# A change to a kernel

A Trainium2 kernel in raw Bass. Each change is traced through the code before it is run; then its result is given, and at the end why.

## The inputs

From the reference program:

~~~python
D_MODEL = 1024
BATCH = 1
SEQ = 1024
DEPTH = 2
DEC_BATCH = 8
DEC_SEQ = 8
PAST_LEN = 8192
PAGE_SIZE = 128
N_EVEN = (DEPTH + 1) // 2
N_ODD = DEPTH // 2
RET_HEADS = 4
RET_DK = D_MODEL // 16
RET_DV = D_MODEL // 8
RET_KEY = RET_HEADS * RET_DK
RET_VALUE = RET_HEADS * RET_DV
RET_CHUNK = 128
ROPE_BASE = 10000.0
LRU_WIDTH = D_MODEL // 2
LRU_BLOCKS = 8
LRU_BLOCK = LRU_WIDTH // LRU_BLOCKS
CONV_W = 4
LRU_C = 8.0
GLA_HEADS = 4
GLA_KEY = D_MODEL // 2
GLA_VALUE = D_MODEL
GLA_DK = GLA_KEY // GLA_HEADS
GLA_DV = GLA_VALUE // GLA_HEADS
GLA_RANK = 16
GLA_TAU = 16.0
GLA_CHUNK = 64
D_FF = 4 * D_MODEL
EPS = 1e-6
EVEN_IN = 2 * RET_KEY + 2 * RET_VALUE + 2 * LRU_WIDTH
EVEN_SPLITS = (RET_KEY, 2 * RET_KEY, 2 * RET_KEY + RET_VALUE, 2 * RET_KEY + 2 * RET_VALUE,
               2 * RET_KEY + 2 * RET_VALUE + LRU_WIDTH)
EVEN_MIX = RET_VALUE + LRU_WIDTH
ODD_IN = 2 * GLA_KEY + 2 * GLA_VALUE + GLA_RANK
kernel_name = 'hybrid_retention_rglru_gla_decode_step'
~~~

The reference program's inputs, by name, type and shape:

~~~text
x_prompt: float32 [1, 1024, 1024]
x_sample: float32 [8, 8, 1024]
state_ret: float32 [1, 8, 4, 64, 128]
state_lru: float32 [1, 8, 512]
state_conv: float32 [1, 8, 3, 512]
state_gla: float32 [1, 8, 4, 128, 256]
norm_mix: float32 [2, 1024]
norm_mlp: float32 [2, 1024]
norm_final: float32 [1024]
w_in_even: float32 [1, 1024, 2560]
w_out_even: float32 [1, 1024, 1024]
conv_w: float32 [1, 4, 512]
conv_b: float32 [1, 512]
lru_w_a: float32 [1, 8, 64, 64]
lru_b_a: float32 [1, 512]
lru_w_i: float32 [1, 8, 64, 64]
lru_b_i: float32 [1, 512]
lru_lambda: float32 [1, 512]
w_in_odd: float32 [1, 1024, 3088]
gla_w_gate2: float32 [1, 16, 512]
gla_b_gate: float32 [1, 512]
gla_norm: float32 [1, 256]
w_out_odd: float32 [1, 1024, 1024]
w_up: float32 [2, 1024, 4096]
w_down: float32 [2, 4096, 1024]
~~~

## The kernel

This version passes the check below. Parts that the changes do not touch are left out, as marked.

~~~python
from contextlib import ExitStack
import numpy as np
import concourse.bass as bass
from concourse import mybir
ALU = mybir.AluOpType
ACT = mybir.ActivationFunctionType
AX = mybir.AxisListType
F32 = mybir.dt.float32
F32R = mybir.dt.float32r
U32 = mybir.dt.uint32
P = 128
D = 1024
KT = D // P
SEQ = 1024
NS, LS = 8, 8
TS = NS * LS
# ... lines 17 to 22 left out
CHUNKS = [(c * CH, CH) for c in range(SEQ // CH)] + [(SEQ, TS)]
LAST = len(CHUNKS) - 1
RH, RDK, RDV = 4, 64, 128
# ... lines 26 to 67 left out
def second(n):
# ... lines 69 to 73 left out
def ms_bank(r, g):
    return MS_BANK[g] if r else 6
# ... lines 76 to 90 left out
G_OH = G_MASKS + TS + SLEVELS * TS // 2
G_RS = G_OH + NS
# ... lines 93 to 136 left out
def norm_bank(g, h):
    return 6 if (g, h) == (2, RH - 1) else NORM_BANK[h]
# ... lines 139 to 170 left out
def odd_schedule():
# ... lines 172 to 175 left out
    first = [part for turn in range(3) for part in prepare(0, turn)]
# ... lines 177 to 179 left out
    for h in range(GH):
        fill = fillers(h)
        for p, c in enumerate(ORDER):
# ... lines 183 to 205 left out
            if c == LAST:
# ... lines 207 to 236 left out
def build(nc, xT, ws, prm_in, csa, csg, cs_in, wla, wli, wg2_in, st_ret, st_lru, st_conv, st_gla,
          yT, retp_o, rets_o, lru_o, conv_o, glap_o, glas_o, x_spill):
    ctx = ExitStack()
    with ctx:
        def sb(name, shape, dt=F32):
            return ctx.enter_context(nc.sbuf_tensor(name, shape, dt))
        def freed(name, shape, dt=F32):
            with nc.sbuf_tensor(name, shape, dt) as t:
                return t
        def sem(name):
            return ctx.enter_context(nc.semaphore(name))
        X = sb("X", [P, 8, T])
        RA0 = freed("RA0", [P, 2, 8, T], F32R)
        GA = freed("GA", [P, 16, T])
        RA1 = sb("RA1", [P, 2, 8, T], F32R)
        EB = freed("EB", [P, 16, T])
        RB = sb("RB", [P, 2, 8, T], F32R)
        WR = sb("WR", [P, 2, 1024])
        WH = sb("WH", [P, 2, 1024], F32R)
        WL = sb("WL", [P, 2, 1024], F32R)
        WS = freed("WS", [P, 2, 768], F32R)
        CST = sb("CST", [P, 1536])
# ... lines 259 to 264 stand in the diff
        RAW = freed("RAW", [P, 4, T])
        SMALL = sb("SMALL", [P, N_SMALL + T])
        EV = OD = SMALL[:, 0:N_SMALL]
        TR = SMALL[:, N_SMALL:N_SMALL + T]
        LW = TR[:, 0:1024].rearrange("p (w f n) -> p w f n", w=2, f=4)
# ... lines 270 to 278 left out
        KM = [w.rearrange("p (b d) -> p b d", b=2) for w in (EV[0:TS, 2648:3160], EV[0:TS, 768:1280])]
        SM = EV[:, 1024:1368]
        MIXED = [4, 5, 6, 7, 0, 1, 2, 3]
        PS = ctx.enter_context(nc.psum_tensor("PS", [P, 8, 512], F32))
# ... lines 283 to 308 left out
        consts_set = sem("consts_set")
# ... lines 310 to 325 left out
        gl_high, gl_ready, x0_ready, gn_sum = sem("gl_high"), sem("gl_ready"), sem("x0_ready"), sem("gn_sum")
# ... lines 327 to 331 left out
        gn_sq, gn_ms, gn_log, gn_rs, gn_done = sem("gn_sq"), sem("gn_ms"), sem("gn_log"), sem("gn_rs"), sem("gn_done")
# ... lines 333 to 349 left out
        def bank_free(n, g, o, two, after_two):
            if two and o == 1:
                return 6 * n + g + 1
            if second(n - 1) or apart(n) or apart(n - 1):
                return 6 * n - 12 + 2 * (g + 1)
            return 6 * n - 6 + (4 + g if after_two else 2 * (g + 1))
        def bank(n, g):
# ... lines 357 to 360 left out
            return 3 + g if second(n) or apart(n) else g
# ... lines 362 to 365 left out
        NB = EB[:, 0:2, :].rearrange("p a t -> p (a t)")[:, 0:RH * 384].rearrange("p (h n) -> p h n", h=RH)
# ... lines 367 to 372 left out
        gKM = GA[0:TS, 6, 0:NS * GDK].rearrange("p (b d) -> p b d", b=NS)
# ... lines 374 to 383 left out
        GDEC = OD[:, 2944:2960]
        gRT = [OD[:, 2560:2944], OD[:, 3072:3456]]
        rounded = RA1[:, :, :, :].rearrange("p a t n -> p (a t n)")[0:96, 7 * T + at[0]:]
        GLH, WGH = rounded[:, 0:T], rounded[:, T:T + GH * GDK]
# ... lines 388 to 393 stand in the diff
        gSP = lambda h: X[:, 2 * h, :]
        gB = lambda h: X[:, 2 * h + 1, :]
        RING = [3 * t + g for t in range(8) for g in range(3) if (t, g) not in ((6, 2), (7, 2))]
        def odd_dst(u, g):
# ... lines 398 to 415 left out
        def state(c, i=0, j=0):
            return {6: 14, 7: 15, LAST: 6 + 2 * i + j}.get(c, c)
# ... lines 418 to 428 left out
        def update(h, c, pair=0):
            return (2 * PAIRS + 4) * h + {6: 10, 7: 11, LAST: 6 + pair}.get(c, c)
# ... lines 431 to 444 left out
        def last_square(m, size):
            return SQ2[:, 416 * (m % 2):416 * (m % 2) + size]
        block = ctx.enter_context(nc.Block())
        @block.sync
        def _(sp):
# ... lines 450 to 457 left out
            sp.dma_start(CST[:, 0:N_CSA], csa).then_inc(csa_loaded, 16)
# ... lines 459 to 481 left out
        def _(pool):
            def parts(n, half, slot, first):
                pool.wait_ge(w_loaded[slot], 16 * half + 16)
                pool.wait_ge(gemm_done, 6 * n - 6)
                for q in range(QW):
                    nc.gpsimd.tensor_tensor(WH[:, slot, QC * q:QC * (q + 1)], WR[:, slot, QC * q:QC * (q + 1)],
                                            ZERO[:, 0:1].to_broadcast([P, QC]), ALU.add).then_inc(w_high, 1)
                for q in range(QW):
                    pool.wait_ge(w_high, QW * n + q + 1)
                    nc.gpsimd.tensor_tensor(WL[:, slot, QC * q:QC * (q + 1)], WR[:, slot, QC * q:QC * (q + 1)],
                                            WH[:, slot, QC * q:QC * (q + 1)].bitcast(F32), ALU.subtract).then_inc(w_split, 1)
            def low_part(n, slot):
                pool.wait_ge(w_high, QW * (n + 1))
                for q in range(QW):
                    nc.gpsimd.tensor_tensor(WL[:, slot, QC * q:QC * (q + 1)], WR[:, slot, QC * q:QC * (q + 1)],
                                            WH[:, slot, QC * q:QC * (q + 1)].bitcast(F32), ALU.subtract).then_inc(w_split, 1)
            def blocks(n, slot, sig):
# ... lines 499 to 506 left out
                nc.gpsimd.tensor_tensor(a22, a21, a22, ALU.add).then_inc(w_comb, 1)
                pool.wait_ge(w_comb, 4 * sig + 1)
                nc.gpsimd.tensor_tensor(a21, a11, a21, ALU.subtract).then_inc(w_comb, 1)
                pool.wait_ge(w_comb, 4 * sig + 2)
                nc.gpsimd.tensor_tensor(a11, a22, a11, ALU.subtract).then_inc(w_comb, 1)
                pool.wait_ge(w_comb, 4 * sig + 3)
                nc.gpsimd.tensor_tensor(a12, a12, a11, ALU.subtract).then_inc(w_comb, 1)
# ... lines 514 to 553 left out
            for j in range(4):
                n = N_STEPS - 4 + j
                pool.wait_ge(w_loaded[n % 2], 16 * (n // 2) + 16)
                nc.gpsimd.tensor_tensor(RB[:, 0, j, 0:1024], WR[:, n % 2, :], ZERO[:, 0:1].to_broadcast([P, 1024]),
                                        ALU.add).then_inc(w_high, QW)
                pool.wait_ge(w_high, QW * (n + 1))
                nc.gpsimd.tensor_tensor(RB[:, 1, j, 0:1024], WR[:, n % 2, :], RB[:, 0, j, 0:1024].bitcast(F32),
                                        ALU.subtract).then_inc(w_split, QW)
        @block.tensor
        def _(pe):
            def mm(out, lhsT, rhs, start, stop):
                return nc.tensor.matmul(out, lhsT, rhs, start=start, stop=stop, skip_group_check=True)
            def group(n, slot, g, src, tiles, w0, o=0, two=False, after_two=False, signal=2, part=None):
# ... lines 567 to 570 left out
                if not second(n) and not early(n, g) and part != 1:
# ... lines 572 to 574 left out
                for j, k in enumerate(tiles):
# ... lines 576 to 578 left out
                    mm(out, wh, hi, j == 0 and part != 1, False)
                    mm(out, wh, lo, False, False)
                    last = mm(out, wl, hi, False, j == len(tiles) - 1 and part != 0)
# ... lines 582 to 588 left out
            def first_step(n, src, f, norm=None, after_two=False, order=range(KT), between=None):
                slot = n % 2
                pe.wait_ge(w_split, QW * (n + 1))
                for at, k in enumerate(order):
# ... lines 593 to 596 left out
                    for g, (s, size) in enumerate(GROUPS):
# ... lines 598 to 607 left out
                        mm(out, wh, hi, at == 0, False)
                        mm(out, wh, lo, False, False)
                        last = mm(out, wl, hi, False, at == KT - 1)
                        if at == KT - 1:
                            last.then_inc(gemm_done, 2)
                if norm is not None:
                    rms(norm)
            def rms_group(g, r):
                s, size = GROUPS[g]
                nc.tensor.matmul(PS[:, ms_bank(r, g), 0:size], ONES[:, :], RS[:, s:s + size],
                                 start=True, stop=True).then_inc(ms_done, 1)
            def rms(r):
                pe.wait_ge(consts_set, 2)
                pe.wait_ge(square_used, 7 * (r + 1))
                rms_group(0, r)
                if r:
                    rms_group(1, r)
# ... lines 625 to 627 left out
            def up_step(n, slot, j, free):
                pe.wait_ge(w_split, QW * (n + 1))
                for g, (s, size) in enumerate(GROUPS):
# ... lines 631 to 637 left out
                    for k in range(KT):
                        wh, wl = WH[:, slot, k * P:(k + 1) * P], WL[:, slot, k * P:(k + 1) * P]
                        hi, lo = RB[:, 0, k, s:s + size], RB[:, 1, k, s:s + size]
                        mm(out, wh, hi, k == 0, False)
                        mm(out, wh, lo, False, False)
                        last = mm(out, wl, hi, False, k == KT - 1)
                    last.then_inc(gemm_done, 2)
            def down_blocks(n, slot, j, layer, sig, made):
# ... lines 646 to 651 left out
                for name, slot_b, bank0, fresh in PRODUCTS:
# ... lines 653 to 674 left out
                    for half in range(2):
                        cols = slice(BN * half, BN * (half + 1))
                        out = PS[:, bank0 + half, 0:BN]
                        for k in range(2):
                            rows = slice(P * k, P * (k + 1))
                            hi, lo = BS[:, slot_b, 0, k, cols], BS[:, slot_b, 1, k, cols]
                            mm(out, wh[:, rows], hi, fresh and k == 0, False)
                            mm(out, wh[:, rows], lo, False, False)
                            last = mm(out, wl[:, rows], hi, False, k == 1)
# ... lines 684 to 687 left out
            def down_last(n, slot, j, layer):
                for o in range(2):
                    for g, (s, size) in enumerate(GROUPS):
# ... lines 691 to 699 left out
                        for q, k in enumerate(KORD):
                            cols = slice((4 * o + q) * P, (4 * o + q + 1) * P)
                            wh, wl = WH[:, slot, cols], WL[:, slot, cols]
                            hi, lo = H7[:, k, s:s + size], RAWR[:, k, s:s + size]
                            mm(out, wh, hi, q == 0, False)
                            mm(out, wh, lo, False, False)
                            last = mm(out, wl, hi, False, q == FCH - 1)
# ... lines 707 to 728 left out
            def last_down(n0):
                pe.wait_ge(a_low, 8)
                for g, (s, size) in enumerate(ENDS):
                    for m in range(KT):
# ... lines 733 to 742 left out
                        for i, k in enumerate(KORD):
                            at = (4 * (m % 2) + i) * P
                            wh, wl = RB[:, 0, m // 2, at:at + P], RB[:, 1, m // 2, at:at + P]
                            hi, lo = H7[:, k, s:s + size], RAWR[:, k, s:s + size]
                            mm(out, wh, hi, i == 0, False)
                            mm(out, wh, lo, False, False)
                            last = mm(out, wl, hi, False, i == FCH - 1)
# ... lines 750 to 753 left out
            def last_rms(g):
                s, size = ENDS[g]
                pe.wait_ge(square_used, 7 * 4 + 7 * (g + 1) - g // 2)
                if g:
                    pe.wait_ge(rs_log, 3 * 4 + g)
                if g < 2:
                    nc.tensor.matmul(PS[:, 7, 0:size], ONES[:, :], RS[:, s:s + size],
                                     start=True, stop=True).then_inc(ms_done, 1)
                else:
                    nc.tensor.matmul(PS[:, 7, 0:size], ONES[:, :], RS[:, s:s + size], start=True, stop=False,
                                     skip_group_check=True)
                    pe.wait_ge(square_ready, 8 * 4 + KT * 3)
                    nc.tensor.matmul(PS[:, 7, 0:size], ONES[:, :], last_square(KT - 1, size), start=False, stop=True,
                                     skip_group_check=True).then_inc(ms_done, 1)
            def head_sum(item):
                g, h = item[1:]
                size = GROUPS[g][1]
                if h == 0:
                    pe.wait_ge(rn_sq, g + 1)
                    pe.wait_ge(kv_copied, 2 * before("RA", item))
                if h == 2:
                    pe.wait_ge(sc_masked, before("RA", item))
                if h == 3 and g < 2:
                    pe.wait_ge(s_updated, states_before(item))
                nc.tensor.matmul(PS[:, norm_bank(g, h), 0:size], ONES[:, :], NB[:, h, 0:size],
                                 start=True, stop=True).then_inc(rn_ms, 1)
            ident = CST[:, A_ID:A_ID + P]
            for item in even:
                kind = item[0]
                if kind in "GS":
                    u = item[1]
                    if u == 0:
                        pe.wait_ge(consts_set, 1)
                        for _ in range(16):
                            nc.tensor.matmul(PS[:, 7, 0:P], ONES[:, :], ONES[:, :], start=True, stop=True)
                        first_step(0, RA0, 0)
                    else:
                        if len(item) == 4:
                            half = range(KT // 2 * item[3], KT // 2 * (item[3] + 1))
                            group(u, u % 2, item[2], RA0, half, half[0], part=item[3])
                            continue
                        for g in (range(3) if kind == "G" else [item[2]]):
# ... lines 796 to 819 left out
                elif kind == "RA":
# ... lines 821 to 833 left out
                    if before("RCU", item):
                        pe.wait_ge(s_updated, state(LAST, PAIRS - 1, 0) + 1)
# ... lines 836 to 843 left out
                    for j in range(2):
                        out = PS[0:n, 5, 2 * n * j:2 * n * (j + 1)].rearrange("p (h t) -> p h t", h=2)
                        last = mm(out, KN[:, j, s:s + n], X[:, 2 * j:2 * j + 2, s:s + n], j == 0, j == 1)
# ... lines 847 to 889 left out
                elif kind == "RCU":
# ... lines 891 to 896 left out
                    else:
                        pe.wait_ge(s_updated, state(LAST, i, j) - RH + 1)
# ... lines 899 to 936 left out
            for item in odd:
# ... lines 938 to 964 left out
                elif kind == "A":
# ... lines 966 to 976 left out
                    if c == 7:
                        pe.wait_ge(gs_updated, update(h, LAST, PAIRS - 1) + 1)
# ... lines 979 to 987 left out
                elif kind == "A2":
                    h, c = item[1:]
                    score(h, c, range(SPLIT) if c < LAST else range(SLEVELS)).then_inc(gsc_done, 1)
                elif kind == "B":
# ... lines 992 to 1001 left out
                    if c == LAST:
                        for v in range(2):
                            mm(PS[:, 6, 128 * v:128 * v + TS], kvt[0:TS, 128 * (v + 1):128 * (v + 2)], gSCS[0:TS, :],
# ... lines 1005 to 1009 left out
                    if c:
                        for v in range(2):
                            mm(PS[:, 6, 128 * v:128 * (v + 1)], gST[:, 128 * v:128 * (v + 1)], gQD[e % 2][:, loc:loc + n],
                               v == 0, False)
                    for v in range(2):
                        last = mm(PS[:, 6, 128 * v:128 * (v + 1)], kvt[:, 128 * (v + 1):128 * (v + 2)], gSC[k % 2],
# ... lines 1016 to 1021 left out
                    mm(PS[:, 7, 0:256], kvt[:, 0:128], kvt[:, 128:384], True, True).then_inc(gu_done, 1)
                elif kind == "CO":
# ... lines 1024 to 1027 left out
                    for b in (2 * i, 2 * i + 1):
                        loc = SEQ - GROUPS[2][0] + LS * b
                        for v in range(2):
                            last = mm(PS[:, 6, 128 * v + LS * b:128 * v + LS * (b + 1)],
# ... lines 1032 to 1035 left out
                elif kind == "CU":
                    h, i = item[1:]
                    kvt = gKVT[place(h, LAST) % 2]
# ... lines 1039 to 1041 left out
                    if i == 1:
                        pe.wait_ge(gkv_copied, place(h, LAST) + 2)
                    else:
                        pe.wait_ge(gs_updated, update(h, LAST, max(i - 1, 0)))
                    for j in range(2):
                        last = mm(PS[:, CU_BANK[i], 256 * j:256 * (j + 1)], gKM[:, 2 * i + j, :], kvt[0:TS, 128:384], j == 0, j == 1)
                    last.then_inc(gu_done, 1)
                elif kind == "GNM":
                    h, g = item[1:]
                    size = GROUPS[g][1]
# ... lines 1052 to 1058 stand in the diff
                for v in range(2):
                    last = nc.tensor.matmul(PS[:, 7, 0:320], ONES[:, :], gSQ[:, 384 * v:384 * v + 320], start=v == 0, stop=v == 1)
                last.then_inc(gn_ms, 1)
            for m in range(N_OUT):
                n = B_ODD_OUT + m
                if m == 0:
                    first_step(n, RA1, 4, between=last_head_sum)
                else:
                    step(n, n % 2, RA1)
# ... lines 1068 to 1070 left out
        def _(act):
            count = [0]
            def link(ins):
                count[0] += 1
                ins.then_inc(act_step, 1)
                act.wait_ge(act_step, count[0])
# ... lines 1077 to 1088 left out
                A(dst[:, 0, k, :], X[:, k, :], ACT.Copy, scale=scale).then_inc(h_high, counts)
            def square(r, k, SQ):
                if k > 1:
                    act.wait_ge(square_used, 7 * r + k - 1)
                A(RS[:, :] if k == 0 else SQ, X[:, k, :], ACT.Square).then_inc(square_ready, 1)
            def rstd(r):
                other(ACT.Ln)
                act.wait_ge(consts_set, 2)
                for g, (s, size) in enumerate(GROUPS):
                    act.wait_ge(ms_done, 3 * r + g + 1)
                    A(RS[:, s:s + size], PS[:, ms_bank(r, g), 0:size], ACT.Ln, bias=EPST[:, 0:1], scale=1.0 / D).then_inc(rs_log, 1)
                logs()
                act.wait_ge(rs_log, 3 * (r + 1))
                for g in range(3):
                    A(RS[:, grp(g)], RS[:, grp(g)], ACT.Exp, scale=-0.5).then_inc(rs_ready, 1)
# ... lines 1104 to 1215 left out
            def last_log(g):
# ... lines 1217 to 1219 left out
                A(RS[:, end(g)], PS[:, 7, 0:size], ACT.Ln, bias=EPST[:, 0:1], scale=1.0 / D).then_inc(rs_log, 1)
            def last_exp(g):
                logs()
                act.wait_ge(rs_log, 3 * 4 + g + 1)
                A(RS[:, end(g)], RS[:, end(g)], ACT.Exp, scale=-0.5).then_inc(rs_ready, 1)
# ... lines 1225 to 1244 left out
            def first_square(k):
                A(RS[:, :] if k == 0 else EB[:, 8 + k, :], X[:, k, :], ACT.Square).then_inc(square_ready, 1)
# ... lines 1247 to 1257 left out
            A(LV[:, 2, :], LV[:, 1, :], ACT.Ln, bias=EPST[:, 1:2]).then_inc(lam_act, 1)
            for item in even:
# ... lines 1260 to 1333 left out
                elif kind == "RN1":
# ... lines 1335 to 1340 left out
                    A(NB[:, :, 0:size], X[:, 0:4, s:s + size], ACT.Square).then_inc(rn_sq, 1)
# ... lines 1342 to 1348 left out
                elif kind == "RN2":
# ... lines 1350 to 1352 left out
                    A(NB, NB, ACT.Exp, scale=-0.5).then_inc(rn_rs, 1)
# ... lines 1354 to 1365 left out
                elif kind == "RT":
                    logs()
                    act.wait_ge(rn_log, RH * 3)
                    for h in range(RH):
                        A(NB[:, h, 0:320], NB[:, h, 0:320], ACT.Exp, scale=-0.5).then_inc(rn_rs, 1)
# ... lines 1371 to 1383 left out
            act.dma_start(CST[:, 0:N_CSG], csg).then_inc(csg_loaded, 16)
# ... lines 1385 to 1388 left out
            for item in odd:
# ... lines 1390 to 1397 left out
                elif kind == "SPA":
# ... lines 1399 to 1404 left out
                    A(gB(h)[:, cols], gB(h)[:, cols], ACT.Ln, bias=EPST[:, 1:2]).then_inc(lg_soft, 1)
# ... lines 1406 to 1456 left out
                elif (kind == "B" and item[2] < LAST) or (kind == "CO" and item[2] == PAIRS - 1):
# ... lines 1458 to 1464 left out
                    if c == 6:
                        act.wait_ge(gs_updated, update(h, LAST, PAIRS - 1) + 1)
# ... lines 1467 to 1475 left out
                elif kind == "GNM":
# ... lines 1477 to 1479 left out
                    act.wait_ge(gn_ms, 3 * h + g + 1)
                    A(gSQ[:, 0:size], PS[:, 7, 0:size], ACT.Ln, bias=EPST[:, 0:1], scale=1.0 / GDV).then_inc(gn_log, 1)
                    logs()
                    act.wait_ge(gn_log, 3 * h + g + 1)
                    A(gSQ[:, 0:size], gSQ[:, 0:size], ACT.Exp, scale=-0.5).then_inc(gn_rs, 1)
# ... lines 1485 to 1491 left out
                elif kind in ("MIX", "MH"):
                    k = item[1]
                    if k == 0:
                        act.wait_ge(gsc_done, len(PLACES))
                        act.wait_ge(gkv_turned, len(PLACES))
                        act.wait_ge(gu_done, update(GH - 1, LAST, PAIRS - 1) + 1)
# ... lines 1498 to 1521 left out
        def _(dve):
# ... lines 1523 to 1529 left out
            def link(ins):
                step(ins)
                settle()
            def low(f, k, dst, gain, at=None, counts=1):
                dve.wait_ge(h_high, 8 * f + (k if at is None else at) + 1)
                hi = dst[:, 0, k, :].bitcast(F32)
                if gain is None:
                    V.tensor_tensor(dst[:, 1, k, :], X[:, k, :], hi, ALU.subtract).then_inc(h_low, 1)
                else:
                    V.scalar_tensor_tensor(dst[:, 1, k, :], X[:, k, :], prm(C_NORM + 8 * gain + k), hi,
                                           ALU.mult, ALU.subtract).then_inc(h_low, counts)
            def add_square(r, k, SQ):
# ... lines 1542 to 1546 left out
                V.tensor_tensor(RS[:, :], RS[:, :], SQ, ALU.add).then_inc(square_used, 1)
            def project(n, g, dst, norm):
# ... lines 1549 to 1551 left out
                V.tensor_tensor(dst, PS[:, bank(n, g), 0:size], RS[:, s:s + size], ALU.mult).then_inc(psum_free, 2)
            def outputs(n0, turn, f, gain, norm, at):
                for m in range(N_OUT):
                    dve.wait_ge(xr_loaded[m], 16 * (turn + 1))
                    for g, (s, size) in enumerate(GROUPS):
                        dve.wait_ge(gemm_done, 6 * (n0 + m) + 2 * (g + 1))
                        V.tensor_tensor(X[:, m, s:s + size], PS[:, bank(n0 + m, g), 0:size], EB[:, at(m), s:s + size],
                                        ALU.add).then_inc(psum_free, 2)
# ... lines 1560 to 1564 left out
            def mlp(n0, layer, f, gain, norm):
# ... lines 1566 to 1572 left out
                def combine(made, q):
                    made = made + 4 * q
                    first, second = RAW[:, 2 * q, :], RAW[:, 2 * q + 1, :]
# ... lines 1576 to 1581 left out
                    lower(slice(5, 7), pair_of(second)).then_inc(bs_low, 1)
                    dve.wait_ge(bs_low, made + 2)
                    V.tensor_tensor(b11, b12, b11, ALU.subtract).then_inc(bs_t, 1)
                    dve.wait_ge(bs_t, made + 1)
                    V.tensor_tensor(b12, b22, b12, ALU.subtract).then_inc(bs_t, 1)
                    dve.wait_ge(bs_t, made + 2)
                    V.tensor_tensor(b22, b22, b11, ALU.subtract).then_inc(bs_t, 1)
                    dve.wait_ge(bs_t, made + 3)
                    V.tensor_tensor(b21, b21, b22, ALU.subtract).then_inc(bs_t, 1)
                    dve.wait_ge(bs_high, made + 3)
                    lower(slice(1, 3), pair_of(first)).then_inc(bs_low, 1)
                    dve.wait_ge(bs_high, made + 4)
                    lower(slice(3, 5), pair_of(second)).then_inc(bs_low, 1)
                    dve.wait_ge(bs_low, made + 4)
                def block_low(k):
                    dve.wait_ge(a_high, 4 * layer + k + 1)
                    V.tensor_tensor(RAWR[:, k, :], RAW[:, k, :], H7[:, k, :].bitcast(F32), ALU.subtract).then_inc(a_low, 1)
# ... lines 1599 to 1633 left out
                def down(n, j):
                    for o in range(2):
                        for g, (s, size) in enumerate(GROUPS):
                            dve.wait_ge(gemm_done, 6 * n + 3 * o + g + 1)
                            x = X[:, 2 * j + o, s:s + size]
                            V.tensor_tensor(x, PS[:, LAST_BANK[o][g], 0:size], x, ALU.add).then_inc(psum_free, 1)
# ... lines 1640 to 1682 left out
            def end_s16(j):
                step(V.tensor_tensor(X[:, 2 * j, HT:T], X[:, 2 * j, HT:T], S16[:, j, :], ALU.add))
                both = pair_of(X[:, 2 * j + 1, :])
                step(V.tensor_tensor(both, both, S16[:, j, :].unsqueeze(1).to_broadcast([P, 2, HT]), ALU.add))
                settle()
            def last_add(g, m):
# ... lines 1689 to 1692 left out
                V.tensor_tensor(RS[:, end(g)], RS[:, end(g)], SQ2[:, 416 * (m % 2):416 * (m % 2) + size],
                                ALU.add).then_inc(square_used, 1)
            def scale_out(g, k):
                dve.wait_ge(rs_ready, 3 * 4 + g + 1)
                V.scalar_tensor_tensor(X[:, k, end(g)], X[:, k, end(g)], prm(C_NORM + 32 + k), RS[:, end(g)],
                                       ALU.mult, ALU.mult).then_inc(y_ready, 1)
            OUT_AT = [(0, 0, 0, 0, 0), (0, 2, 4, 6, 8), (0, 0, 1, 2, 3)]
            def last_down(n0):
                for g, (s, size) in enumerate(ENDS):
                    for m in range(KT):
# ... lines 1703 to 1709 left out
                        V.tensor_tensor(X[:, m, end(g)], PS[:, END_BANK[q % 7], 0:size], X[:, m, end(g)],
                                        ALU.add).then_inc(psum_free, 1)
# ... lines 1712 to 1719 left out
                        scale_out(g - 1, k)
                dve.wait_ge(rs_ready, 3 * 4 + 3)
                for k0, k1 in ((0, 3), (3, KT - 1)):
                    dve.wait_ge(y_scaled, k1)
# ... lines 1724 to 1730 stand in the diff
            def first_add(k):
                dve.wait_ge(square_ready, k + 1)
                if k > 1:
                    dve.wait_ge(square_used, k - 1)
                V.tensor_tensor(RS[:, :], RS[:, :], EB[:, 8 + k, :], ALU.add).then_inc(square_used, 1)
            dve.wait_ge(w_high, QW)
            V.tensor_tensor(WL[:, 0, :], WR[:, 0, :], WH[:, 0, :].bitcast(F32), ALU.subtract).then_inc(w_split, QW)
            for g in range(3):
                dve.wait_ge(h0_high, g + 1)
                V.scalar_tensor_tensor(RA0[:, 1, 0, grp(g)], X[:, 0, grp(g)], prm(C_NORM), RA0[:, 0, 0, grp(g)].bitcast(F32),
                                       ALU.mult, ALU.subtract).then_inc(h0_low, 1)
# ... lines 1742 to 1745 left out
            V.tensor_tensor(WL[:, 1, :], WR[:, 1, :], WH[:, 1, :].bitcast(F32), ALU.subtract).then_inc(w_split, QW)
            for k in range(1, KT):
                first_add(k)
            def decay_rates():
                dve.wait_ge(lam_act, 1)
                lam, e, logw = PRM[:, C_LAM:C_LAM + LT], LV[:, 1, :], LV[:, 2, :]
                link(V.tensor_scalar(LV[:, 3, :], e, 1.0, None, ALU.add))
                link(V.tensor_scalar(LV[:, 3, :], LV[:, 3, :], -1.0, None, ALU.add))
                link(V.tensor_scalar(LV[:, 4, :], LV[:, 3, :], 0.0, None, ALU.is_equal))
                link(V.tensor_tensor(LV[:, 3, :], LV[:, 3, :], LV[:, 4, :], ALU.add))
                link(V.reciprocal(LV[:, 5, :], LV[:, 3, :]))
                link(V.tensor_tensor(LV[:, 6, :], logw, e, ALU.mult))
                link(V.tensor_tensor(LV[:, 6, :], LV[:, 6, :], LV[:, 5, :], ALU.mult))
                link(V.tensor_tensor(LV[:, 4, :], LV[:, 4, :], e, ALU.mult))
                link(V.tensor_tensor(LV[:, 6, :], LV[:, 6, :], LV[:, 4, :], ALU.add))
                link(V.tensor_scalar(LV[:, 7, :], lam, -1.0, 0.0, ALU.mult, ALU.max))
                link(V.tensor_tensor(LV[:, 7, :], LV[:, 7, :], LV[:, 6, :], ALU.add))
                link(V.tensor_scalar(LV[:, 8, :], LV[:, 7, :], 8.0, None, ALU.mult))
# ... lines 1764 to 1766 left out
            def times_table(out, in_, col, cols):
                step(V.tensor_tensor(by_chunk(out), by_chunk(in_),
                                     CST[:, col:col + CH].unsqueeze(1).to_broadcast([P, LAST, CH]), ALU.mult))
                step(V.tensor_tensor(out[:, SEQ:T], in_[:, SEQ:T], CST[:, cols:cols + TS], ALU.mult))
            def mask_scores(c):
                k = EORDER.index(c)
                s, n = CHUNKS[c]
                col = A_MASK if c < LAST else A_MASKS
# ... lines 1775 to 1777 left out
                V.tensor_tensor(SC[k % 2][0:n, 0:RH * n], PS[0:n, 5, 0:RH * n], CST[0:n, col:col + RH * n],
                                ALU.mult).then_inc(sc_masked, 1)
            def mask_keys(i):
                kv = KVT[EORDER.index(LAST) % 2]
                V.tensor_tensor(KM[i % 2], kv[0:TS, 0:256].unsqueeze(1).to_broadcast([TS, 2, 256]),
                                CST[0:TS, A_OH + 2 * i:A_OH + 2 * i + 2].unsqueeze(2).to_broadcast([TS, 2, 256]),
                                ALU.mult).then_inc(km_built, 1)
            def early_low(h):
                dve.wait_ge(early_high, h + 1)
                step(V.tensor_tensor(RA1[:, 1, h, 0:768], X[:, h, 0:768], RA1[:, 0, h, 0:768].bitcast(F32), ALU.subtract))
            def late_low(h):
                dve.wait_ge(h_high, 8 + 4 + h + 1)
                last = V.tensor_tensor(RA1[:, 1, h, 768:T], X[:, h, 768:T], RA1[:, 0, h, 768:T].bitcast(F32), ALU.subtract)
                settle()
                last.then_inc(h_low, 1)
            for item in even:
# ... lines 1794 to 1829 left out
                elif kind == "L1":
# ... lines 1831 to 1835 left out
                    V.scalar_tensor_tensor(X[:, f, :], EB[:, 12 + f, :], 1.0, X[:, f, :], ALU.add, ALU.mult).then_inc(l1_dve, 1)
# ... lines 1837 to 1852 left out
                elif kind == "ROPE":
                    w = item[1]
                    first, second = EB[:, 2 * w, :], EB[:, 2 * w + 1, :]
# ... lines 1856 to 1934 left out
                elif kind == "RT":
# ... lines 1936 to 1938 left out
                    def late_norm(h):
                        x = X[:, h, grp(2)]
                        dve.wait_ge(rn_rs, 2 + h + 1)
                        V.tensor_tensor(x, x, NB[:, h, 0:320], ALU.mult).then_inc(mix_done, 1)
# ... lines 1943 to 1968 left out
            for item in odd:
                kind = item[0]
                if kind == "S" and item[3:] != (0,):
# ... lines 1972 to 1982 left out
                    elif UNITS[u][0] == "q":
# ... lines 1984 to 1986 left out
                        V.scalar_tensor_tensor(odd_dst(u, g), PS[:, bank(n, g), 0:size], float(GDK) ** -0.5, RS[:, s:s + size],
# ... lines 1988 to 1990 left out
                elif kind == "GL":
                    dve.wait_ge(gl_high, 2)
                    for out, of in ((WGH[64:96, :], WG2[64:96, :]), (GLH[32:64, :], GLR[32:64, :])):
                        V.tensor_tensor(out, of, out.bitcast(F32), ALU.subtract).then_inc(gl_ready, 1)
                elif kind == "L":
# ... lines 1996 to 2000 left out
                    V.tensor_scalar(gSP(h)[:, s:s + size], PS[:, lg_bank(i), 0:size], prm(C_BG + h), -1.0, ALU.add,
                                    ALU.mult).then_inc(lg_read, 1)
                elif kind == "SPD":
                    h, g0, g1 = item[1:]
                    cols = slice(GROUPS[g0][0], GROUPS[g1 - 1][0] + GROUPS[g1 - 1][1])
                    dve.wait_ge(lg_soft, nth("SPA", *item[1:]))
                    link(V.scalar_tensor_tensor(gSP(h)[:, cols], gSP(h)[:, cols], 0.0, gB(h)[:, cols], ALU.max, ALU.add))
                    for c in range(3 * g0, 3 * g1):
                        s, n = CHUNKS[c]
                        keep = ONES[:, 0:n] if c < LAST else CST[:, G_RS:G_RS + TS]
                        if c == LAST:
                            dve.wait_ge(csg_loaded, 16)
                        last = V.tensor_tensor_scan(gB(h)[:, s:s + n], keep, gSP(h)[:, s:s + n], 0.0, ALU.mult, ALU.add)
                        if c < 3 * g1 - 1:
                            step(last)
                    settle()
                    last.then_inc(b_ready, 1)
                    dve.wait_ge(b_ready, nth(*item))
                elif kind == "KD":
# ... lines 2020 to 2025 left out
                    def to_last(a, b, n):
                        w = gB(h)[:, s + a:s + b].rearrange("p (c n) -> p c n", n=n)
                        return V.tensor_tensor(gKD[e % 2][:, a:b].rearrange("p (c n) -> p c n", n=n), w,
                                               w[:, :, n - 1:n].to_broadcast([P, (b - a) // n, n]), ALU.subtract)
# ... lines 2030 to 2035 left out
                elif kind == "X":
# ... lines 2037 to 2043 left out
                    mid = w[:, :, (1 << v) - 1:1 << v].to_broadcast([P, n // (2 << v), 2 << v])
                    V.tensor_tensor(gLV[e % 2][:, v, 0:n].rearrange("p (b n) -> p b n", n=2 << v), w, mid,
                                    ALU.subtract).then_inc(d_ready, 1)
# ... lines 2047 to 2076 left out
                elif kind == "A2":
# ... lines 2078 to 2080 left out
                    levels, col = (FINE, G_MASK) if c < LAST else (SLEVELS, G_MASKS)
# ... lines 2082 to 2086 left out
                    scores = gSCS[0:n, :] if c == LAST else gSC[k % 2]
                    keep = CST[:, :].bitcast(U32)
                    link(V.copy_predicated(scores, keep[0:n, col:col + n], flat[0:n, 0:n]))
                    for v in range(levels):
                        at = n + n // 2 * v
                        by_block = lambda w: w.rearrange("p (b n) -> p b n", n=1 << v)
                        last = V.copy_predicated(halves(scores, v)[1], by_block(keep[0:n, col + at:col + at + n // 2]),
                                                 by_block(flat[0:n, at:at + n // 2]))
                        if v < levels - 1:
                            link(last)
                    settle()
                    last.then_inc(gsc_masked, 1)
                    if c == LAST:
                        kvt = gKVT[k % 2]
                        dve.wait_ge(gkv_copied, k + 1)
                        V.tensor_tensor(gKM, kvt[0:TS, 0:GDK].unsqueeze(1).to_broadcast([TS, NS, GDK]),
                                        CST[0:TS, G_OH:G_OH + NS].unsqueeze(2).to_broadcast([TS, NS, GDK]),
                                        ALU.mult).then_inc(gkm_built, 1)
                elif kind == "B" and item[2] < LAST:
# ... lines 2106 to 2112 left out
                    else:
                        dve.wait_ge(gs_updated, u)
                        V.scalar_tensor_tensor(gST, gST, GDEC[:, c:c + 1], PS[:, 7, 0:256],
                                               ALU.mult, ALU.add).then_inc(gs_updated, 1)
                elif kind == "CU":
                    h, i = item[1:]
                    dve.wait_ge(gu_done, update(h, LAST, i) + 1)
                    for j in range(2):
                        b = 2 * i + j
                        last = V.scalar_tensor_tensor(gSB[:, b, :], gSB[:, b, :], GDEC[:, 8 + b:9 + b],
                                                      PS[:, CU_BANK[i], 256 * j:256 * (j + 1)], ALU.mult, ALU.add)
# ... lines 2124 to 2126 left out
                    last.then_inc(gs_updated, 1)
                elif kind == "GN1":
                    h, g = item[1:]
                    if (h, g) == (GH - 1, 2):
# ... lines 2131 to 2137 stand in the diff
                    if (h, g) == (GH - 1, 2):
                        dve.wait_ge(gmix_done, 24)
                    for v in range(2):
                        x = X[:, 2 * h + v, grp(g)]
                        last = V.scalar_tensor_tensor(x, x, prm(C_GN + v), gSQ[:, 0:GROUPS[g][1]], ALU.mult, ALU.mult)
# ... lines 2143 to 2155 left out
                elif kind == "MEL":
                    k = item[1]
                    dve.wait_ge(early_high, RH + k - 5)
                    step(V.tensor_tensor(RA1[:, 1, k, 0:768], X[:, k, 0:768], RA1[:, 0, k, 0:768].bitcast(F32), ALU.subtract))
                elif kind == "MT":
# ... lines 2161 to 2166 left out
                    V.tensor_tensor(RA1[:, 1, k, 768:T], X[:, k, 768:T], RA1[:, 0, k, 768:T].bitcast(F32),
                                    ALU.subtract).then_inc(h_low, 1)
# ... lines 2169 to 2178 left out
def constants():
# ... lines 2180 to 2187 left out
    ts = np.arange(TS)
# ... lines 2189 to 2191 left out
    for h in range(RH):
# ... lines 2193 to 2195 left out
        a[0:TS, A_MASKS + TS * h:A_MASKS + TS * (h + 1)] = scale * np.exp(-(ts % LS + 1)[:, None] * lg[h]) * same
    a[:, A_DQ:A_DQ + CH] = np.exp((i + 1)[None] * lg_part)
    a[:, A_DQS:A_DQS + TS] = np.exp((ts % LS + 1)[None] * lg_part)
# ... lines 2199 to 2224 left out
def weight_stream(w_in_even, w_out_even, w_in_odd, w_out_odd, w_up, w_down):
# ... lines 2226 to 2244 left out
    first = {"q": lambda h: 128 * h, "k": lambda h: 512 + 128 * h, "v": lambda h, e: 1024 + 256 * h + 128 * e,
# ... lines 2246 to 2296 left out
~~~

## The check

Each version is built for the chip and then run in the instruction-level simulator with its race detector on. The run must end, and the outputs must be finite and agree with the reference within bounds. A version can fail by a data race, a semaphore race, a deadlock, NaN or inf, wrong values, a read of memory that it has not written, or a refusal by the build. The simulator fills memory that was never written with NaN and refuses most reads of bytes that still belong to an earlier tile. The race detector takes semaphore waits and drains, with what follows from them, as order. Queue order serves between TensorE's matmuls and transposes, except in the row-tile case below; on another engine it does not order a compute instruction's write after an earlier compute instruction's read, whatever the distance. It also counts as data races, when nothing orders them, two engines on one PSUM bank and 32-partition quadrant, reads included; two matmuls from different row tiles of one tiling mode into one bank and quadrant; and two Pool instructions in which different Q7 cores both read or both write the same 16 partitions, the cores being counted from each operand's start partition. A wait on an engine's compute instruction covers its earlier compute instructions. Most reads of SBUF or PSUM bytes last written under another tensor's name are refused, padding included.

## Change 1, to the kernel above

~~~diff
--- before.py
+++ after.py
@@ -259,6 +259,7 @@
         RS = sb("RS", [P, T])
         FEW = sb("FEW", [P, N_PRM + 4])
         PRM, ZERO, EPST = FEW[:, 0:N_PRM], FEW[:, N_PRM:N_PRM + 2], FEW[:, N_PRM + 2:]
+        ONESR = freed("ONESR", [P, P], F32R)
         ONES = sb("ONES", [P, P])
         N_SMALL = 3456
         RAWR = freed("RAWR", [P, 4, T], F32R)
@@ -388,6 +389,7 @@
         WG2 = OD[0:96, 0:512]
         gKVT = [OD[:, 1024:1408], OD[:, 1408:1792]]
         gSQ = OD[:, 1792:2560]
+        gSQR = RAWR[:, :, :].rearrange("p k t -> p (k t)")[:, 1792:2560]
         gSC = [MK[:, 0:CH], MK[:, CH:2 * CH]]
         gSCS = MK[:, 2 * CH:2 * CH + TS]
         gRE = [MK[:, 320:640], MK[:, 640:960]]
@@ -1052,7 +1054,8 @@
                     if (h, g) != (GH - 1, 2):
                         pe.wait_ge(gn_sum, 3 * h + g + 1)
                         pe.wait_ge(gs_updated, update(h, LAST, PAIRS - 2) + 1 if g == 1 else updates_before(item))
-                        nc.tensor.matmul(PS[:, 7, 0:size], ONES[:, :], gSQ[:, 0:size], start=True, stop=True).then_inc(gn_ms, 1)
+                        mm(PS[:, 7, 0:size], ONESR[:, :], gSQR[:, 384:384 + size], True, False)
+                        mm(PS[:, 7, 0:size], ONESR[:, :], gSQR[:, 0:size], False, True).then_inc(gn_ms, 1)
             def last_head_sum():
                 pe.wait_ge(gn_sq, 3 * GH)
                 pe.wait_ge(gs_updated, update(GH - 1, 7) + 1)
@@ -1724,7 +1727,8 @@
                     V.tensor_tensor(X[:, k0:k1, end(2)], X[:, k0:k1, end(2)],
                                     RS[:, end(2)].unsqueeze(1).to_broadcast([P, k1 - k0, ENDS[2][1]]), ALU.mult).then_inc(y_ready, k1 - k0)
                 scale_out(2, KT - 1)
-            V.memset(ONES[:, :], 1.0).then_inc(consts_set, 1)
+            link(V.memset(ONES[:, :], 1.0))
+            V.tensor_scalar(ONESR[:, :], ONES[:, :], 0.0, None, ALU.add).then_inc(consts_set, 1)
             V.memset(EPST[:, 0:1], EPS).then_inc(consts_set, 1)
             V.memset(EPST[:, 1:2], 1.0).then_inc(consts_set, 1)
             V.memset(LW[:, :, :, :], 0.0).then_inc(lw_zero, 1)
@@ -2131,7 +2135,10 @@
                         continue
                     size = GROUPS[g][1]
                     dve.wait_ge(gn_sq, 3 * h + g + 1)
-                    V.tensor_tensor(gSQ[:, 0:size], gSQ[:, 0:size], gSQ[:, 384:384 + size], ALU.add).then_inc(gn_sum, 1)
+                    first, second = gSQ[:, 0:size], gSQ[:, 384:384 + size]
+                    link(V.tensor_tensor(first, first, second, ALU.add))
+                    link(V.tensor_scalar(gSQR[:, 384:384 + size], first, 0.0, None, ALU.add))
+                    V.tensor_tensor(gSQR[:, 0:size], first, second, ALU.subtract).then_inc(gn_sum, 1)
                 elif kind == "GN2":
                     h, g = item[1:]
                     dve.wait_ge(gn_rs, 3 * h + g + 1)
~~~

### Trace

1. The hunks in order.
- Hunk 1 adds `ONESR = freed("ONESR", [P, P], F32R)` just before `ONES = sb("ONES", [P, P])`.
- Hunk 2 adds `gSQR`, columns 1792:2560 of the flattened `RAWR`.
- Hunk 3 (PE, GNM) replaces one fp32 matmul into `PS[:, 7, 0:size]` by two float32r matmuls with `ONESR`, on `gSQR[:, 384:384+size]` and `gSQR[:, 0:size]`. `gn_ms` moves to the second.
- Hunk 4 (DVE start) links the `ONES` memset and adds a `tensor_scalar` from `ONES` into `ONESR`, which now carries the first `consts_set` increment.
- Hunk 5 (DVE, GN1) sums into `first`, rounds it into `gSQR[:, 384:...]`, writes `first - second` into `gSQR[:, 0:size]`, and increments `gn_sum` on the last.

2. Addresses. `freed` allocates and releases at once, so the next allocation appears to start at the same place, as with `RA0`/`GA`/`RA1` and `EB`/`RB`. `ONESR` and `ONES` then share 128 × 4 = 512 bytes per partition under two names. `RAWR` (freed), `RAW` (freed) and `SMALL` follow one another in the same way. `T` = 1024 + 64 = 1088, so `RAWR` has 4352 columns; `SMALL` has 3456 + 1088 = 4544. `gSQR` columns 1792:2560 lie inside `RAWR` and cover the bytes of `gSQ = OD[:, 1792:2560]`, since `OD = SMALL[:, 0:N_SMALL]`. No space is added.

3. Hunk 4, order. `link` on DVE is `step(ins)` then `settle()`; their bodies are left out, and the use in `decay_rates` is a same-engine read-after-write chain. The memset is therefore waited for before `tensor_scalar` reads `ONES`. The count of `consts_set` stays 3: the `ONESR` write gives 1, the `EPST` memsets 2 and 3. `pe.wait_ge(consts_set, 1)` now covers the `ONESR` write, and by the check's rule the earlier memset. The extra `step` raises only the DVE's own running count. The values are 1.0 + 0.0 = 1.0, in place with full overlap. Ordering closes here.

4. Hunk 4, names. Who last wrote the 512 bytes, and under which name are they next read? The sequence on those bytes:
- DVE `V.memset(ONES[:, :], 1.0)`: written as `ONES`.
- DVE `V.tensor_scalar(ONESR[:, :], ONES[:, :], 0.0, None, ALU.add)`: read as `ONES`, legal; written as `ONESR`, all 128 × 128 elements.
- PE, item `u == 0`: `pe.wait_ge(consts_set, 1)`, then 16 times `nc.tensor.matmul(PS[:, 7, 0:P], ONES[:, :], ONES[:, :], start=True, stop=True)`.

That wait is met only by the `ONESR` write, so on every schedule the first of these matmuls reads `ONES` when its bytes were last written as `ONESR`. No printed line writes `ONES` again. The check states that most reads of bytes last written under another tensor's name are refused. The same read recurs in `rms_group`, `head_sum`, `last_rms`, `last_head_sum` and in `keep = ONES[:, 0:n]` of the scan. This is a stale-name read at the first PE instruction of the kernel.

5. Is the aliasing of step 2 certain? The allocator is not printed. The printed code supports it: `GA` and `EB` are used long after `freed` returns, and `WL` reads `WH[...].bitcast(F32)` or `RA1[:, 0, h, ...].bitcast(F32)` whenever rounded bytes are read back, which keeps the tensor's own name. The diff relies on it as well, giving `gSQR` the offsets of `gSQ`. Were `ONESR` not under `ONES`, it would lie under another live tensor, and the finding would shift rather than vanish.

6. Hunk 5 by hand. Group sizes follow from `0:768`, `768:T` and `0:320`: 384, 384, 320. For h=0, g=0: `dve.wait_ge(gn_sq, 1)`; `first` = `SMALL` columns 1792:2176, `second` = 2176:2560.
- Instruction 1 writes a + b into `first` as `SMALL`.
- Instruction 2 writes round(a + b) through `gSQR[:, 384:768]`, columns 2176:2560, as `RAWR`.
- Instruction 3 reads `first` and `second`, where `second = gSQ[:, 384:384 + size]` is a view of `SMALL`, with no `bitcast` of `gSQR`.

The arithmetic is the intended split: low = sum − high, and high + low summed by the PE gives the old value. The name is not: `second` is read as `SMALL` right after `link` has waited for its write as `RAWR`. This is a second refused read, met in the odd layer. For g=2, size 320, the columns are 1792:2112 and 2176:2496, with the same pattern; (3, 2) is skipped by `continue`.

7. Hunk 5, order. Each instruction is linked to the one before, so instruction 2's write of `second` follows instruction 1's read, and instruction 3's write of `first` follows instruction 2's read. `gn_sum` still rises once per item: (0,0) gives 1, (1,1) gives 5, (3,1) gives 11, matching `pe.wait_ge(gn_sum, 3 * h + g + 1)`. Both inputs start at partition 0. Any earlier `step` left unsettled is only waited for sooner, which forms no cycle within one engine.

8. Hunk 3. The PE reads `gSQR` under `RAWR`, the name of both writes in step 6, after the `gn_sum` wait. The pair is `start=True` then `start=False` on the same columns of bank 7; the Trainium skill, PSUM — Partial Sum Buffer, says the first clears the bank's written-bits and a later one adds where the bit is set, so the sum is right. The Trainium skill, TensorE: Matmul & The Clock Gate, says matmuls start and end in program order, so `gn_ms` on the second covers both. ACT then writes `gSQ[:, 0:size]` after `act.wait_ge(gn_ms, 3 * h + g + 1)`, which orders it behind the PE's read, and GN2 reads it as `SMALL`, the name ACT wrote. The next squares into `gSQ[:, 384:]` and their waits are left out.

9. Legality. Float32r on both matmul operands is the form of `mm(out, wh, hi, ...)`. DVE output into float32r appears in `V.tensor_tensor(RAWR[:, k, :], ...)` in `block_low`; for `tensor_scalar` with such an output the Trainium skill does not say. Later reads of `RAWR` in `last_down` follow fresh `block_low` writes. No printed line gives a refusal at build.

10. Weighing. Semaphore counts and orders hold, and the numbers would be right on shared bytes. Two reads under the wrong name are certain on every schedule. The first is the warm-up matmul reading `ONES` after the `ONESR` write, at the very start; the second is `second` in GN1. A build refusal over the new float32r operands is possible but unsupported by the printed lines. The forecast is a refused read of bytes that belong to another tensor's name.

Verdict before the run: it reads memory that it has not written, or goes out of bounds (chance of passing: 7 in 100).

### Result

The version read memory that it had not written, or went out of bounds.

~~~text
RuntimeError: Attempt to read data for sbuf tensor ONES (id: 20) accessed memory that's potentially conflicting with
  - ONESR (line 244, 
~~~

## Trying a fix

Step 4 found it: the message names `ONES` as the tensor read and `ONESR` as the conflicting one; it is cut after line 244. Step 6 found the like slip on `second`. Repair needs one owner for the ones, and `bitcast` for the rounded sum.

~~~diff
--- before.py
+++ after.py
@@ -260,6 +260,6 @@
         FEW = sb("FEW", [P, N_PRM + 4])
         PRM, ZERO, EPST = FEW[:, 0:N_PRM], FEW[:, N_PRM:N_PRM + 2], FEW[:, N_PRM + 2:]
-        ONESR = freed("ONESR", [P, P], F32R)
-        ONES = sb("ONES", [P, P])
+        ONESR = sb("ONESR", [P, P], F32R)
+        ONES = ONESR[:, :].bitcast(F32)
         N_SMALL = 3456
         RAWR = freed("RAWR", [P, 4, T], F32R)
@@ -1728,8 +1728,7 @@
                                     RS[:, end(2)].unsqueeze(1).to_broadcast([P, k1 - k0, ENDS[2][1]]), ALU.mult).then_inc(y_ready, k1 - k0)
                 scale_out(2, KT - 1)
-            link(V.memset(ONES[:, :], 1.0))
-            V.tensor_scalar(ONESR[:, :], ONES[:, :], 0.0, None, ALU.add).then_inc(consts_set, 1)
-            V.memset(EPST[:, 0:1], EPS).then_inc(consts_set, 1)
-            V.memset(EPST[:, 1:2], 1.0).then_inc(consts_set, 1)
+            link(V.memset(EPST[:, 1:2], 1.0))
+            V.tensor_scalar(ONESR[:, :], EPST[:, 1:2].to_broadcast([P, P]), 0.0, None, ALU.add).then_inc(consts_set, 1)
+            V.memset(EPST[:, 0:1], EPS).then_inc(consts_set, 2)
             V.memset(LW[:, :, :, :], 0.0).then_inc(lw_zero, 1)
             def first_add(k):
@@ -2139,5 +2138,5 @@
                     link(V.tensor_tensor(first, first, second, ALU.add))
                     link(V.tensor_scalar(gSQR[:, 384:384 + size], first, 0.0, None, ALU.add))
-                    V.tensor_tensor(gSQR[:, 0:size], first, second, ALU.subtract).then_inc(gn_sum, 1)
+                    V.tensor_tensor(gSQR[:, 0:size], first, gSQR[:, 384:384 + size].bitcast(F32), ALU.subtract).then_inc(gn_sum, 1)
                 elif kind == "GN2":
                     h, g = item[1:]
~~~

`ONES` becomes a view of `ONESR`, written once by a rounding instruction from the ones in `EPST`, so no name changes on those bytes. `consts_set` still ends at 3 and the space is unchanged. In GN1 the high half is read under `RAWR`, which wrote it. The remaining risks are a left-out use of `ONES` that needs a tensor rather than a view, and a left-out square that overwrites the second half before `gn_ms`. Both seem unlikely. Chance of passing: 77 in 100.

The patched version passed the check.

The pass confirms that both parts work together; neither was tested alone, nor was the patched version run on a chip. By the code it is a naming cure: the same ones and the same high half are read from the same bytes, so only the check is quieted. Both float32r matmuls stay, and the patch adds no wait. The forecast's view on left-out `ONES` uses and squares was a guess, which the pass bears out.

## Why change 1 failed

The deciding rule is the check's: most reads of bytes last written under another tensor's name are refused. Before the change, the memset under `ONES` was the last printed write to those bytes, so its readers were safe. `gSQ` was both written and read under the name of `SMALL`.

By the code only the checker objects: the accesses are ordered by `link` and `consts_set`, and 1.0 + 0.0 leaves ones in place (not run on a chip).

The trace in hindsight. Step 4 decided it. One clause of step 5 is wrong: the lines that read `RA1[:, 0, h, ...].bitcast(F32)` write `RA1[:, 1, h, ...]`, not `WL`; its point about names holds. Steps 2 and 5 inferred the aliasing without a printed allocator; the message settles it for `ONESR` and `ONES`. Step 4's "first PE instruction" rests on the unprinted order of `even`, and the printed part of the message does not name the instruction that read `ONES`. Step 3 rests on the left-out `step` and `settle`. Step 5's alternative placement was a guess. Step 6's second fault was not reached; the patched version no longer has that read. Step 9's doubt is settled for the build: `tensor_scalar` into float32r and the new matmul operands were accepted.

To carry over. When a change lays one tensor over the bytes of another and writes through it, list every later read of those bytes and check that each uses the name of the last write. A `bitcast` view of the written tensor keeps that name; the aliased tensor does not.
